# A change to a kernel

A Trainium2 kernel in raw Bass. Each change is traced through the code before it is run; then its result is given, and at the end why.

## The inputs

From the reference program:

~~~python
D_MODEL = 1024
BATCH = 1
SEQ = 256
DEPTH = 4
CHUNK = 64
N_MIXERS = 3
NORM_EPS = 1e-6
N_SUBLAYER_NORMS = 6
HG_EXPAND = 128
HG_HEADS = D_MODEL // HG_EXPAND
HG_F_DIM = HG_HEADS * HG_EXPAND
HG_V_DIM = D_MODEL // HG_HEADS
HG_BLOCK = 16
HG_MID = HG_BLOCK // 2
DA_HEAD_DIM = 64
DA_HEADS = D_MODEL // (2 * DA_HEAD_DIM)
DA_Q_BLOCK = 128
POOL_WINDOWS = (2, 4, 8, 16)
POOL_GROUPS = len(POOL_WINDOWS)
POOL_GROUP_DIM = D_MODEL // POOL_GROUPS
D_FF = 2816
N_A = (DEPTH + 2) // 3
N_B = (DEPTH + 1) // 3
N_C = DEPTH // 3
DEPTH_2 = 2
N_HYB = (DEPTH_2 + 1) // 2
N_REC = DEPTH_2 // 2
CONV_K = 4
D_SSM = D_MODEL
SSM_HEAD_DIM = 64
SSM_HEADS = D_SSM // SSM_HEAD_DIM
SSM_GROUPS = 2
SSM_STATE = 128
SSM_CONV_DIM = D_SSM + 2 * SSM_GROUPS * SSM_STATE
SSD_CHUNK = 128
FOX_HEAD_DIM = 128
FOX_HEADS = 8
D_FOX = FOX_HEADS * FOX_HEAD_DIM
Q_BLOCK = 128
HYB_IN = D_SSM + SSM_CONV_DIM + SSM_HEADS + 3 * D_FOX + FOX_HEADS
D_RNN = D_MODEL
RNN_BLOCKS = 8
RG_LRU_C = 8.0
def setup_inputs(seed=0):
    out = dict(first_inputs(seed))
    for name, value in second_inputs(seed + 1).items():
        if name != "x":
            out[name + "_2"] = value
    return out
def setup_inputs(seed=0):
    import zlib
    import numpy as np
    out = dict(_drawn_inputs(seed))
    spreads = {}
    factors = {'ssm_conv_b_2': 5.172,
     'ssm_d_2': 2.833,
     'ssm_norm_g_2': 10.138,
     'rec_b_a_2': 46.761,
     'rec_b_x_2': 21.878,
     'fox_b_f_2': 2.829}
    for name, (base, spread) in spreads.items():
        noise = np.random.default_rng([zlib.crc32(name.encode()), seed]).standard_normal(out[name].shape)
        drawn = base * np.exp(spread * noise) if base else spread * noise
        out[name] = __import__('jax').numpy.asarray(drawn.astype(out[name].dtype))
    for name, factor in factors.items():
        out[name] = (out[name] * factor).astype(out[name].dtype)
    return out
~~~

## The kernel

This version passes the check below. Parts that the changes do not touch are left out, as marked.

~~~python
import math
from contextlib import ExitStack
from functools import partial
import numpy as np
import concourse.bass as bass
import concourse.mybir as mybir
from concourse.alu_op_type import AluOpType as ALU
F32 = mybir.dt.float32
F32R = mybir.dt.float32r
I32 = mybir.dt.int32
ACT = mybir.ActivationFunctionType
AX_X = mybir.AxisListType.X
P = 128
T = 256
TT = T // P
D = 1024
KD = D // P
FF = 2816
KF = FF // P
PC = 256
SLOTS = 5
AHEAD = 4
PANEL = KD * PC
# ... lines 24 to 37 left out
FFN, HGRN, DIFF, POOL, HYB, REC = "ffn", "hgrn", "diff", "pool", "hyb", "rec"
class Segment:
    def __init__(self, name, panels, wide=0, reads=None, first_half=0, whole=False, tokens=(), parts=False):
        self.name, self.panels, self.wide, self.first_half = name, panels, wide, first_half
        self.whole, self.tokens, self.parts = whole, tokens, parts
        self.reads = panels - wide - (wide > 0) - len(tokens) if reads is None else reads
    def read(self, p):
        return self.r0 + p - self.wide - sum(t < p for t in self.tokens)
def build(nc, a, out):
# ... lines 47 to 54 stand in the diff
        subs.append(ffn(2 * l, g))
        if l % 3 == 0:
            j = l // 3
# ... lines 58 to 64 stand in the diff
        subs.append(ffn(2 * l + 1, g + 4))
    for l in range(2):
        g = VEC_GAIN2 + 6 * l
        subs.append(ffn(8 + 2 * l, g))
# ... lines 69 to 76 stand in the diff
                Segment("rec_gate_last", 3, reads=0, whole=True), out_proj("rec_out")]))
        subs.append(ffn(9 + 2 * l, g + 4))
    panels = reads = copies = fills = ffns = mixers = 0
    splits_before, whole_panels = [], set()
    log1ps = hgrns = token_mixers = token_panels = 0
    for n, s in enumerate(subs):
# ... lines 83 to 95 left out
        for seg in s["segs"]:
            seg.g0, seg.r0, seg.c0, seg.t0 = panels, reads, copies, token_panels
            copies += seg.reads if s["kind"] == FFN else 2 * (seg is s["segs"][0])
# ... lines 99 to 105 stand in the diff
    ctx = ExitStack()
    with ctx:
# ... lines 108 to 110 left out
        def sem(name):
            if name not in sems:
                sems[name] = ctx.enter_context(nc.semaphore(name))
            return sems[name]
        ones = sb("ones", [P, P])
        raw_offset = nc.sbuf_base
        raw = sb("raw", [P, SLOTS, PANEL])
        wlo = nc.alloc_sbuf_tensor_at("wlo", [P, SLOTS, PANEL], F32R, offset=raw_offset)
# ... lines 119 to 125 stand in the diff
        silu = sb("silu", [P, 2 * T])
# ... lines 127 to 134 left out
        MB = 10
# ... lines 136 to 147 left out
        skiprow = sb("skiprow", [P, SSM_H])
# ... lines 149 to 154 stand in the diff
        pm = ctx.enter_context(nc.psum_tensor("pm", [P, 4, 2 * T], F32))
        psum_stat = pm[:, 3, 0:T]
        token_stat = pm[:, 3, T:T + TT]
        in_banks = (pp[:, 0:2, :], pp[:, 2:4, :])
# ... lines 159 to 168 left out
        def landings(g):
            return 16 * (g // SLOTS + (g % SLOTS > 1))
# ... lines 171 to 188 left out
        R_GATE, R_X, R_CONV, R_R, R_I, R_A, R_A2, R_TH = (mix[:, b] for b in range(8))
# ... lines 190 to 241 left out
        def dve_rec(dve, s, read_out, split):
# ... lines 243 to 297 left out
            for t, q in enumerate(halves):
# ... lines 299 to 305 left out
                for p in (2 * t, 2 * t + 1):
                    dve.wait_ge(sem("rec_gelu"), p + 1)
                    q = slice(2 * p, 2 * p + 2)
                    v.tensor_tensor(R_A[:, q, :], R_R[:, q, :], R_GATE[:, q, :], ALU.mult).then_inc(sem("rec_gated"), 1)
            read_out(s["segs"][4], s)
        def pe_rec(pe, s, products, down_products, out_products, first_of, column_sums, keep_clock):
            products(s["segs"][0], xs, first=lambda: first_of(s), sums=lambda: column_sums(s), hook=lambda p: None)
            def gate_panel(g, p):
                slot = g % SLOTS
                pe.wait_ge(sem(f"raw_landed_{slot}"), landings(g))
# ... lines 316 to 328 left out
            pe.wait_ge(sem(f"raw_landed_{block % SLOTS}"), landings(block))
# ... lines 330 to 342 left out
            begin, rows, rest = out_products
            begin(s, 0)
            begin(s, 1)
# ... lines 346 to 357 stand in the diff
        P_OUT, P_RC, P_FIRST = mix[:, 4], mix[:, 5, 0:8, 0:PAD], mix[:, 6, 0:2, 0:PAD]
# ... lines 359 to 371 left out
        def dve_pool(dve, s, read_out, split):
# ... lines 373 to 381 left out
            def means(g):
# ... lines 383 to 392 left out
                first = slice(PAD, 2 * PAD)
                v.tensor_tensor(P_FIRST, src[:, :, first], P_RC[:, g:g + 1, :].to_broadcast([P, 2, PAD]), ALU.mult)
                dve.drain()
                v.tensor_tensor(P_OUT[:, tiles, 0:PAD], P_FIRST, u[:, :, first], ALU.subtract).then_inc(sem("pool_means"), 1)
# ... lines 397 to 405 left out
        def pe_pool(pe, s, products, down_products, out_products, first_of, column_sums, keep_clock):
            seg, order = s["segs"][1], (6, 7, 4, 5, 2, 3, 0, 1)
            begin, rows, rest = out_products
            products(s["segs"][0], xs, first=lambda: first_of(s), sums=lambda: column_sums(s), hook=lambda p: None)
            slot = seg.g0 % SLOTS
            pe.wait_ge(sem(f"raw_landed_{slot}"), landings(seg.g0))
            def group(n):
                g = 3 - n
                pe.wait_ge(sem("pool_means"), n + 1)
                for ft in range(2):
                    for t in range(2):
                        c = (2 * g + t) * PC + ft * P
                        e = nc.tensor.matmul(pm[:, g, ft * T:(ft + 1) * T], raw[:, slot, c:c + P], P_OUT[:, 2 * g + t, :],
                                             start=(t == 0), stop=(t == 1))
                e.then_inc(sem("group_done" if n < 3 else "panel_done"), 1)
            def scaled(k):
                pe.wait_ge(sem("pool_scaled"), 4 - k // 2)
# ... lines 423 to 437 stand in the diff
        AT_DEEP = dict(q=2, k=2, w=2, sq=2, r=2, vt=4, wT=4)
# ... lines 439 to 449 left out
        AT_PLAN = dict(
            pe={3: ["scores0"], 4: ["scores1"], 5: ["turn0", "scores2"], 6: ["turn1", "values0", "scores3"],
# ... lines 452 to 460 stand in the diff
                for name in AT_PLAN[engine].get(p, []):
                    step(name[:-1], int(name[-1]))
            return hook
        def pe_at_step(pe, s):
            mm, dg, t0 = nc.tensor.matmul, P // 2, s["segs"][0].t0
# ... lines 466 to 504 left out
        def act_at_step(act, scale):
            def step(name, n):
                if name == "exp":
                    act.wait_ge(sem("at_max"), n + 1)
                    sc = at_scores(n)
                    for qt in range(TT):
                        for g in range(2):
                            c = 2 * qt + g
                            e = nc.scalar.activation(sc[:, g, AT_QT[qt]], sc[:, g, AT_QT[qt]], ACT.Exp, scale=scale,
                                                     bias=at_col(n, c), accum_out=at_col(n, AT_SUM + c))
                    e.then_inc(sem("at_exp"), 1)
                elif name == "wT":
                    act.wait_ge(sem("at_turned"), n + 1)
                    if n >= 4:
                        act.wait_ge(sem("at_out"), n - 3)
                    nc.scalar.activation(flat_pair(at("wT", n))[:, 0:3 * P], pm[:, 2, 0:3 * P], ACT.Copy).then_inc(sem("at_wT"), 1)
# ... lines 521 to 526 stand in the diff
                    nc.scalar.activation(r, pm[:, at_sum_bank(n), :], ACT.Ln, bias=eps[:, 0:1], scale=1.0 / P)
                    act.drain()
                    nc.scalar.activation(r, r, ACT.Exp, scale=-0.5).then_inc(sem("at_rstd"), 1)
            return step
        def dve_at_step(dve, scale, bias, factor, second, norm_gain):
            v = nc.vector
            def step(name, n):
# ... lines 534 to 566 left out
                elif name == "norm":
# ... lines 568 to 573 stand in the diff
            step = act_at_step(act, DA_SCALE)
            steps_of = at_hook("act", step)
# ... lines 576 to 580 left out
            read_out(s["segs"][0], s, after_first=lambda: rstd(rpre[:, :], 2 * s["n"]), hook=hook,
# ... lines 582 to 590 stand in the diff
            lam_init = 0.8 - 0.6 * math.exp(-0.3 * s["layer"])
            slope = [2.0 ** (-8.0 * (hd + 1) / 8) for hd in range(8)]
            step = dve_at_step(dve, DA_SCALE, dist, lambda hd: -slope[hd] / DA_SCALE, small[:, 5:6], small[:, 6:7])
            steps_of = at_hook("dve", step)
# ... lines 595 to 610 left out
                steps_of(p)
# ... lines 612 to 642 stand in the diff
        def hg_slot(n):
# ... lines 644 to 656 left out
        HG_PANELS = [(name[0], int(name[1])) for name in "f0 q0 f1 q1 v0 f2 v1 q2 f3 v2 q3 v3 g0 g1 g2 g3".split()]
# ... lines 658 to 660 left out
        def hg_dst(p):
            kind, j = HG_PANELS[p]
# ... lines 663 to 752 left out
        def dve_hgrn(dve, s, read_out, split):
# ... lines 754 to 826 left out
            def gated(pair):
# ... lines 828 to 845 left out
        def pe_hgrn(pe, s, products, down_products, out_products, first_of, column_sums, keep_clock):
# ... lines 847 to 896 left out
            begin, rows, rest = out_products
# ... lines 898 to 902 left out
            products(s["segs"][0], xs, first=lambda: first_of(s), sums=lambda: column_sums(s), hook=hook)
            def gated(k):
# ... lines 905 to 917 stand in the diff
# ... lines 918 to 953 left out
# ... lines 954 to 960 stand in the diff
                 19: "weight5 difference6 tile4 wts1 max2 gated0", 20: "weight6 difference7 tile5 wts2 take0 max3",
                 21: "weight7 tile6 wts3 take1 max4 max5", 22: "tile7 take2 wts4 wts5 max6 max7"},
            pe={7: "columns", 9: "cb", 12: "turn_x", 13: "sums0", 14: "states sums1", 15: "off0 sums2 seg0", 16: "off1 sums3 seg1",
                17: "sums4 seg2 scores0", 18: "sums5 seg3 scores1", 19: "turn0 sums6 seg4 scores2",
                20: "turn1 sums7 out0 seg5 scores3", 21: "turn2 out1 seg6 scores4 scores5", 22: "turn3 out2 seg7 scores6 scores7"})
        H_LOG1P = (mix[:, 9, 0:2, :], mix[:, 9, 2:4, :], mix[:, 9, 4:6, :], mix[:, 9, 6:8, :])
        def hyb_hook(engine, first, step):
            def hook(p):
                for name in HYB_PLAN[engine].get(first + p, "").split():
                    step(name)
            return hook
# ... lines 972 to 975 left out
        def act_hyb(act, s, read_out, split, rstd):
# ... lines 977 to 1006 left out
            def numbered(name, n):
# ... lines 1008 to 1027 left out
                elif name == "wT":
                    act.wait_ge(sem("fox_weights_turned"), n + 1)
# ... lines 1030 to 1047 stand in the diff
            e_buf, w_buf, c_buf, ln_buf = H_LOG1P
            n_log = s["ls0"] + 1
            def step(name):
# ... lines 1051 to 1055 left out
                elif name == "rounding":
# ... lines 1057 to 1061 left out
                    v.tensor_tensor(c_buf, e_buf, c_buf, ALU.subtract).then_inc(sem("log1p_w"), 1)
# ... lines 1063 to 1081 left out
                elif name == "columns":
# ... lines 1083 to 1086 left out
                    v.tensor_tensor(H_DECAY, H_LAST, H_COLS[:, 2, :], ALU.subtract).then_inc(sem("hyb_decay_log"), 1)
# ... lines 1088 to 1125 left out
            def numbered(name, n):
# ... lines 1127 to 1144 left out
                elif name == "tile":
                    dve.wait_ge(sem("seg_out"), n + 1)
                    v.scalar_tensor_tensor(mix[:, 6, n, :], mix[:, 6, n, :], rec_col[:, 5, n:n + 1], pm[:, 3, T:2 * T], ALU.mult, ALU.add
                                           ).then_inc(sem("seg_out_read"), 1)
# ... lines 1149 to 1156 left out
                elif name == "max":
# ... lines 1158 to 1160 left out
                    v.tensor_tensor(fox(n)[:, 0:3 * P], pm[:, fox_bank(n), 0:3 * P], causal[:, :, :].rearrange("p n t -> p (n t)"),
                                    ALU.subtract).then_inc(sem("fox_scores_read"), 1)
# ... lines 1163 to 1168 left out
                elif name == "wts":
# ... lines 1170 to 1172 left out
                    for qt in range(TT):
                        x = fox(n)[:, FOX_QT[qt]]
# ... lines 1175 to 1190 stand in the diff
            begin, rows, rest = out_products
# ... lines 1192 to 1195 left out
            def turn(src, dst, signal):
                for b in range(4):
                    t, half = b // 2, b % 2
# ... lines 1199 to 1201 left out
            def step(name):
                if name == "columns":
                    pe.wait_ge(sem("hyb_scans"), 1)
                    for n, src in enumerate((H_DT, H_DT, H_ACS, H_ACS)):
                        nc.tensor.transpose(pm[:, 0, n * P:(n + 1) * P], src[:, chunk[n % 2]], ident[:, :])
                    mm(pm[:, 1, 0:SSM_H], H_ACS[:, P - 1:P].to_broadcast([P, P]), ident[:, 0:SSM_H], start=True, stop=True
                       ).then_inc(sem("hyb_cols"), 1)
                elif name == "cb":
                    pe.wait_ge(sem("hyb_silu"), 1)
                    for g in range(2):
                        nc.tensor.transpose(pm[:, 2, g * P:(g + 1) * P], B[g][:, chunk[0]], ident[:, :])
                        for c in range(TT):
                            e = mm(pm[:, 3, (2 * g + c) * P:(2 * g + c + 1) * P], B[g][:, chunk[c]], C[g][:, chunk[c]],
                                   start=True, stop=True)
                    e.then_inc(sem("hyb_cb"), 1)
                elif name == "turn_x":
                    pe.wait_ge(sem("hyb_silu"), 2)
                    pe.wait_ge(sem("hyb_cb_read"), 1)
                    turn(mix[:, 6], pm, "x_tokens")
                elif name == "states":
                    pe.wait_ge(sem("hyb_x"), 1)
                    for g in range(2):
                        e = mm(pm[:, 2 * g, :], H_BT[:, g * P:(g + 1) * P], H_XD[:, g * 512:(g + 1) * 512], start=True, stop=True)
                    e.then_inc(sem("hyb_states"), 1)
                else:
                    numbered(name[:-1], int(name[-1]))
            def numbered(name, n):
# ... lines 1229 to 1280 left out
                elif name == "out":
# ... lines 1282 to 1286 left out
                    mm(pm[:, 3, 0:P], v_tile[0], wT[:, 0:P], start=True, stop=True)
# ... lines 1288 to 1294 stand in the diff
                if heads:
                    pe.wait_ge(sem("fox_out_read"), heads)
# ... lines 1297 to 1305 stand in the diff
                step(name)
# ... lines 1307 to 1310 left out
                    e = mm(pm[:, 1, g * T:(g + 1) * T], ones[:, :], H_SQUARES[g][:, k, :], start=(k == 0), stop=(k == 3))
# ... lines 1312 to 1318 stand in the diff
        block = ctx.enter_context(nc.Block())
        @block.sync
        def _(sp):
            def load(slot, panel):
                sp.dma_start(raw[:, slot, :], a["weights"][panel]).then_inc(sem(f"raw_landed_{slot}"), 16)
            sp.dma_start(vec[:, :, :], a["vectors"]).then_inc(sem("vectors_loaded"), 16)
            for c in range(4):
                tiles = slice(2 * c, 2 * c + 2)
                sp.dma_start(h[:, tiles, :], a["x_by_feature"][:, tiles, :]).then_inc(sem(f"x_loaded_{c}"), 16)
                for g in range(2):
                    sp.dma_start(raw[:, g, quarter(c)], a["weights"][g][:, quarter(c)]).then_inc(sem(f"first_landed_{g}_{c}"), 16)
# ... lines 1330 to 1334 left out
            with sp.Fori(1, panels // SLOTS) as i:
                for slot in range(SLOTS):
                    sp.wait_ge(sem("panel_done"), SLOTS * i + (slot + 1 - SLOTS))
                    load(slot, SLOTS * i + slot)
            for panel in range(panels // SLOTS * SLOTS, panels):
                sp.wait_ge(sem("panel_done"), panel + 1 - SLOTS)
                load(panel % SLOTS, panel)
            for pair in range(4):
                q = slice(2 * pair, 2 * pair + 2)
                sp.wait_ge(sem("h_ready"), KD * (len(subs) - 1) + pair + 1)
# ... lines 1345 to 1378 left out
        def _(act):
            def split(g):
                if g >= panels or g in whole_panels:
                    return
                slot = g % SLOTS
                act.wait_ge(sem(f"raw_landed_{slot}"), landings(g))
                nc.scalar.activation(whi[:, slot, :], raw[:, slot, :], ACT.Copy).then_inc(sem("weights_hi"), 1)
# ... lines 1386 to 1411 left out
                                             ).then_inc(sem("x_hi"), 1)
# ... lines 1413 to 1423 left out
                                         ).then_inc(sem("x_hi"), 1)
# ... lines 1425 to 1442 left out
            def close_sublayer(s):
                seg, n, g = s["segs"][-1], s["n"], s["gain"] + 1
                banks = in_banks[1]
                for t, k in enumerate((KD - 2, KD - 1)):
                    if t == 0:
                        act.wait_ge(sem("last_tile_begun"), n + 1)
                    else:
                        act.wait_ge(sem("panel_done"), seg.g0 + seg.panels)
# ... lines 1451 to 1455 left out
            def copy_corr(banks, half):
                nc.scalar.activation(two(corr[:, half, :]), banks[:, :, T:2 * T], ACT.Copy).then_inc(sem("corr_copied"), 1)
            def ffn_in(s):
# ... lines 1459 to 1462 left out
                def hidden_of(j):
                    act.wait_ge(sem("hidden_ready"), f + j + 1)
                    nc.scalar.activation(hs[:, 2 * j:2 * j + 2, 0:T], two(hid[:, :]), ACT.Copy).then_inc(sem("hidden_hi"), 1)
# ... lines 1466 to 1488 left out
            def read_out(seg, s, after_first=None, hook=None, token_dst=None):
                closing = seg is s["segs"][-1]
                if closing:
# ... lines 1492 to 1502 stand in the diff
# ... lines 1503 to 1505 left out
                for p in range(seg.wide, seg.panels - closing):
# ... lines 1507 to 1545 left out
        def _(dve):
            v = nc.vector
            def split(g):
                if g >= panels or g in whole_panels:
                    return
                slot = g % SLOTS
                dve.wait_ge(sem("weights_hi"), splits_before[g] + 1)
                v.tensor_tensor(wlo[:, slot, :], raw[:, slot, :], whi[:, slot, :].bitcast(F32), ALU.subtract
                                ).then_inc(sem("weights_lo"), 1)
            def hi_of_tile_0(s):
                v.tensor_scalar(xs[:, 0, 0:T], h[:, 0, :], vec[:, 0, s["gain"]:s["gain"] + 1], None, ALU.mult)
# ... lines 1557 to 1559 left out
                    dve.wait_ge(sem("x_hi"), 7 * s["fill"] + k)
                v.scalar_tensor_tensor(xs[:, k, T:2 * T], h[:, k, :], vec[:, k, s["gain"]:s["gain"] + 1],
                                       xs[:, k, 0:T].bitcast(F32), ALU.mult, ALU.subtract).then_inc(sem("x_lo"), 1)
# ... lines 1563 to 1567 left out
            def input_squares(s, part):
                first, n = slice(0, 2), s["n"]
# ... lines 1570 to 1662 left out
                dve.drain()
# ... lines 1664 to 1669 stand in the diff
                            output_squares(s, 0)
# ... lines 1671 to 1675 left out
                for p in range(seg.wide, seg.panels - closing):
                    half, pair = (p + seg.first_half) % 2, p - seg.wide
# ... lines 1678 to 1688 left out
                    if opening and p < 2:
                        v.tensor_tensor(dst(p), t2[half], r2, ALU.mult).then_inc(sem("opened"), 1)
                    else:
                        dve.wait_ge(sem("panel_done"), seg.g0 + p + 1)
                        v.tensor_tensor(dst(p), in_banks[half][:, :, 0:T], r2, ALU.mult).then_inc(sem("panel_out"), 1)
# ... lines 1694 to 1722 left out
            for g in (1, 5):
                half = vec[:, :, 0:36].rearrange("p k (l s) -> p k l s", s=6)[:, :, :, g]
# ... lines 1725 to 1754 left out
        def _(pe):
# ... lines 1756 to 1770 left out
            def first_pair(seg, fill):
                g = seg.g0
                if fill:
                    pe.wait_ge(sem("weights_lo"), splits_before[g] + 2)
                if seg.r0:
                    pe.wait_ge(sem("panel_out"), seg.r0)
                def rows(k, outputs):
                    for part in ("whi", "wlo") if k == 0 else ("wlo", "whi"):
                        if part == "whi":
                            pe.wait_ge(sem("x_lo"), KD * fill + k + 1)
                        elif k:
                            pe.wait_ge(sem("x_hi"), (KD - 1) * fill + k)
                        for half, ft in outputs:
                            bank, slot, c = in_banks[half][:, ft, :], (g + half) % SLOTS, k * PC + ft * P
                            if part == "whi":
                                e = mm(bank, whi[:, slot, c:c + P], xs[:, k, :], start=(k == 0), stop=(k == KD - 1))
                            else:
                                e = mm(bank[:, 0:T], wlo[:, slot, c:c + P], xs[:, k, 0:T], start=False, stop=False)
                    return e
# ... lines 1790 to 1814 left out
            def token_parts_product(g, half):
                pe.wait_ge(sem("weights_lo"), splits_before[g] + 1)
                for t in range(TT):
                    for k in range(KD):
                        x_hi, x_lo = (xs[:, k, first + t * P:first + (t + 1) * P] for first in (0, T))
# ... lines 1820 to 1824 left out
                pe.wait_ge(sem("weights_lo"), splits_before[g] + 1)
# ... lines 1826 to 1831 left out
            def products(seg, x, first=None, hook=None, sums=None, whole_inputs=0):
                if first is not None:
                    first()
                    if hook is not None:
                        hook(0)
                        hook(1)
                for p in range(2 if first is not None else 0, seg.panels):
                    bank_free(seg, p)
                    if p in seg.tokens and seg.parts:
                        token_parts_product(seg.g0 + p, (p + seg.first_half) % 2)
                    elif p in seg.tokens:
                        pe.wait_ge(sem("x_whole"), whole_inputs)
                        token_product(seg.g0 + p, (p + seg.first_half) % 2)
                    else:
                        panel_product(seg.g0 + p, (p + seg.first_half) % 2, between=sums if p == 2 else None, summed=True)
                    if hook is not None:
                        hook(p)
# ... lines 1849 to 1854 left out
            def down_products(s, wide_rows, last_rows, wide_wait, last_wait):
                seg = s["segs"][-1]
                for p in range(seg.wide):
                    pe.wait_ge(sem("weights_lo"), splits_before[seg.g0 + p] + 1)
                    wide_wait(p)
                    for ft in range(KD):
                        if p == 0 and ft in (4, 6):
                            pe.wait_ge(sem("panel_out"), seg.r0 - (ft == 4))
# ... lines 1863 to 1868 left out
                for pair in range(4):
                    g = seg.g0 + seg.wide + pair
                    pe.wait_ge(sem("weights_lo"), splits_before[g] + 1)
# ... lines 1872 to 1881 left out
            def column_sums(s):
                pe.wait_ge(sem("squares_added"), 3 * s["n"] + 1)
                if s["tokens"]:
                    for t in range(TT):
                        mm(pm[:, 3, T + t:T + t + 1], sq[:, 0, t * P:(t + 1) * P], ones[:, 0:1], start=True, stop=True)
                mm(psum_stat, ones[:, :], sq[:, 0, :], start=True, stop=True).then_inc(sem("squares_summed"), 1)
# ... lines 1888 to 1890 left out
            def first_of(s):
                keep_clock(5 if s["n"] else 7)
                first_pair(s["segs"][0], s["fill"])
# ... lines 1894 to 1896 left out
            def output_sums(s):
                pe.wait_ge(sem("squares_added"), 3 * s["n"] + 3)
# ... lines 1899 to 1907 stand in the diff
                if last in s["segs"][-2].tokens:
# ... lines 1909 to 1915 stand in the diff
                    for p, ft in outputs:
                        e = out_product(s, x, p, ft, k, k == order[0], k == order[-1] and s["segs"][-1].panels == 4)
                        if k == order[-1] and ft == 1:
                            e.then_inc(sem("panel_done"), 1)
# ... lines 1920 to 1926 stand in the diff
                            e = out_product(s, x, p, ft, k, k == 0, k == KD - 1)
                        if p == 3 and ft == 0:
# ... lines 1929 to 1932 left out
            def long_out(s, head, tail, tail_ready):
# ... lines 1934 to 1953 stand in the diff
                            for k in range(KD):
                                e = half(pair, second, ft, k)
                            if ft == 1:
# ... lines 1957 to 1962 left out
            for s in subs:
                segs = s["segs"]
                if s["kind"] == FFN:
                    ffn_in(s)
                    f = s["ffn"] * (FF // PC)
                    down_products(s, range(14), range(14, KF), wide_wait=lambda w: pe.wait_ge(sem("hidden_lo"), f + w + 1),
                                  last_wait=lambda: pe.wait_ge(sem("hidden_lo"), f + FF // PC))
# ... lines 1970 to 1979 left out
def packed_weights(inputs):
# ... lines 1981 to 2010 left out
    parts = []
# ... lines 2012 to 2017 left out
    rows = np.zeros((NVEC, D), np.float32)
# ... lines 2019 to 2057 left out
~~~

## The check

Each version is built for the chip and then run in the instruction-level simulator with its race detector on. The run must end, and the outputs must be finite and agree with the reference within bounds. A version can fail by a data race, a semaphore race, a deadlock, NaN or inf, wrong values, a read of memory that it has not written, or a refusal by the build. The simulator fills memory that was never written with NaN and refuses most reads of bytes that still belong to an earlier tile.

## Change 1, to the kernel above

~~~diff
--- before.py
+++ after.py
@@ -47,8 +47,8 @@
     def ffn(n, gain):
         return dict(kind=FFN, gain=gain, segs=[
             Segment(f"ffn_in_{n}", 2 * FF // PC), Segment(f"ffn_out_{n}", 11, wide=7)])
-    def out_proj(name):
-        return Segment(name, D // PC, reads=0, whole=True)
+    def out_proj(name, parts=False):
+        return Segment(name, D // PC, reads=0, whole=True, parts=parts)
     subs = []
     for l in range(4):
         g = VEC_GAIN1 + 6 * l
@@ -58,7 +58,7 @@
             subs.append(dict(kind=HGRN, gain=g + 2, layer=l, j=j, segs=[
                 Segment(f"hgrn_in_{j}", 4 * D // PC, tokens=(4, 6, 9, 11), parts=True), out_proj(f"hgrn_out_{j}")]))
         elif l == 1:
-            subs.append(dict(kind=DIFF, gain=g + 2, layer=l, segs=[Segment("diff_in", 3 * D // PC, tokens=(4, 9, 10, 11)), out_proj("diff_out")]))
+            subs.append(dict(kind=DIFF, gain=g + 2, layer=l, segs=[Segment("diff_in", 3 * D // PC, tokens=(4, 9, 10, 11), parts=True), out_proj("diff_out", True)]))
         else:
             subs.append(dict(kind=POOL, gain=g + 2, segs=[
                 Segment("pool_in", D // PC), Segment("pool_group", 1, reads=0, whole=True), out_proj("pool_out")]))
@@ -69,8 +69,8 @@
         if l == 0:
             subs.append(dict(kind=HYB, gain=g + 2, segs=[
                 Segment("hyb_small_zx", 1 + (D + 1536) // PC),
-                Segment("hyb_qkv", 3 * D // PC, first_half=1, tokens=(0, 1, 10, 11)),
-                Segment("hyb_out", 2 * D // PC, reads=0, whole=True)]))
+                Segment("hyb_qkv", 3 * D // PC, first_half=1, tokens=(0, 1, 10, 11), parts=True),
+                Segment("hyb_out", 2 * D // PC, reads=0, whole=True, parts=True)]))
         else:
             subs.append(dict(kind=REC, gain=g + 2, segs=[
                 Segment("rec_x", 4), Segment("rec_gate_first", 1, reads=0, whole=True), Segment("rec_block", 1, reads=0, whole=True),
@@ -99,7 +99,7 @@
             token_panels += len(seg.tokens)
             for g in range(panels, panels + seg.panels):
                 splits_before.append(g - len(whole_panels) - min(g, 2))
-                if seg.whole or g - seg.g0 in seg.tokens and not seg.parts:
+                if (seg.whole or g - seg.g0 in seg.tokens) and not seg.parts:
                     whole_panels.add(g)
             panels += seg.panels
             reads += seg.reads
@@ -119,7 +119,9 @@
         whi = sb("whi", [P, SLOTS, PANEL], F32R)
         xs = sb("xs", [P, KD, 2 * T], F32R)
         h = sb("h", [P, KD, T])
+        y_offset = nc.sbuf_base
         y = sb("y", [P, KD, T])
+        yhi = nc.alloc_sbuf_tensor_at("yhi", [P, KD, T], F32R, offset=y_offset)
         corr = sb("corr", [P, 2, 2 * T])
         tsum = sb("tsum", [P, 2, 2 * T])
         gate = sb("gate", [P, 2 * T])
@@ -149,6 +151,7 @@
         mix_offset = nc.sbuf_base
         mix = sb("mix", [P, MB, KD, T])
         hs = nc.alloc_sbuf_tensor_at("hs", [P, KF, 2 * T], F32R, offset=mix_offset)
+        mixlo = nc.alloc_sbuf_tensor_at("mixlo", [P, MB, KD, T], F32R, offset=mix_offset)
         sq = mix[:, MB - 1]
         upd = mix[:, MB - 2]
         pp = ctx.enter_context(nc.psum_tensor("pp", [P, 4, 2 * T], F32))
@@ -346,12 +349,12 @@
             def gated(k):
                 pe.wait_ge(sem("rec_gated"), k // 2 + 1)
             pe.wait_ge(sem("rec_gate_out"), 3)
-            rows(s, R_A, range(4), ((0, 0), (0, 1)), range(KD), gated)
+            rows(s, (R_A,), range(4), ((0, 0), (0, 1)), range(KD), gated)
             pe.wait_ge(sem("rec_gate_out"), 4)
-            rows(s, R_A, range(4), ((1, 0), (1, 1)), range(KD), gated)
-            rows(s, R_A, range(4, KD), ((0, 0), (0, 1)), range(KD), gated)
-            rows(s, R_A, range(4, KD), ((1, 0), (1, 1)), range(KD), gated)
-            rest(s, R_A)
+            rows(s, (R_A,), range(4), ((1, 0), (1, 1)), range(KD), gated)
+            rows(s, (R_A,), range(4, KD), ((0, 0), (0, 1)), range(KD), gated)
+            rows(s, (R_A,), range(4, KD), ((1, 0), (1, 1)), range(KD), gated)
+            rest(s, (R_A,))
         PAD = 16
         P_U = mix[:, 0:2].rearrange("p b k t -> p (b k t)")[:, 0:KD * (PAD + T)].rearrange("p (k t) -> p k t", k=KD)
         P_W = [flat2(mix[:, 2 + n])[:, 0:2 * (PAD + T)].rearrange("p (k t) -> p k t", k=2) for n in range(2)]
@@ -423,15 +426,15 @@
             group(0)
             begin(s, 0)
             begin(s, 1)
-            rows(s, y, (6, 7), ((0, 0), (0, 1), (1, 0), (1, 1)), order, scaled)
+            rows(s, (y,), (6, 7), ((0, 0), (0, 1), (1, 0), (1, 1)), order, scaled)
             group(1)
             group(2)
-            rows(s, y, (4, 5), ((0, 0), (0, 1), (1, 0), (1, 1)), order, scaled)
-            rows(s, y, (2, 3), ((0, 0), (0, 1), (1, 0), (1, 1)), order, scaled)
+            rows(s, (y,), (4, 5), ((0, 0), (0, 1), (1, 0), (1, 1)), order, scaled)
+            rows(s, (y,), (2, 3), ((0, 0), (0, 1), (1, 0), (1, 1)), order, scaled)
             group(3)
-            rows(s, y, (0, 1), ((0, 0), (0, 1)), order, scaled)
-            rows(s, y, (0, 1), ((1, 0), (1, 1)), order, scaled)
-            rest(s, y)
+            rows(s, (y,), (0, 1), ((0, 0), (0, 1)), order, scaled)
+            rows(s, (y,), (0, 1), ((1, 0), (1, 1)), order, scaled)
+            rest(s, (y,))
         AT_QT = (slice(0, P), slice(P, 3 * P))
         AT_SUM, AT_REC = 4, 8
         AT_PANELS = [(name[0], int(name[1])) for name in "q0 k0 q1 k1 v0 q2 k2 q3 k3 v1 v2 v3".split()]
@@ -452,9 +455,9 @@
                 7: ["turn2", "values1", "scores4"], 8: ["turn3", "scores5"], 9: ["turn4", "sums0", "scores6"],
                 10: ["turn5", "values2", "values3", "scores7"], 11: ["turn6", "values4", "values5", "turn7"]},
             act={4: ["exp0"], 5: ["wT0", "exp1"], 6: ["wT1", "exp2"], 7: ["wT2", "exp3"], 8: ["wT3", "square0", "exp4"],
-                 9: ["wT4", "rstd0", "exp5"], 10: ["wT5", "exp6", "exp7"], 11: ["wT6", "square1", "wT7"]},
+                 9: ["wT4", "rstd0", "exp5"], 10: ["hi0", "wT5", "exp6", "exp7"], 11: ["wT6", "square1", "wT7"]},
             dve={3: ["max0"], 4: ["weights0", "max1"], 5: ["weights1", "max2"], 6: ["weights2", "max3"], 7: ["out0", "weights3", "max4"],
-                 8: ["weights4", "max5"], 9: ["weights5", "max6", "norm0"], 10: ["weights6", "out1", "max7", "weights7"],
+                 8: ["weights4", "max5"], 9: ["weights5", "max6", "norm0"], 10: ["weights6", "lo0", "out1", "max7", "weights7"],
                  11: ["out2"]})
         def at_hook(engine, step):
             def hook(p):
@@ -521,6 +524,9 @@
                 elif name == "square":
                     act.wait_ge(sem("at_out_read"), n + 1)
                     nc.scalar.activation(at("sq", n), mix[:, 0, 2 * n:2 * n + 2, :], ACT.Square).then_inc(sem("at_squares"), 1)
+                elif name == "hi":
+                    act.wait_ge(sem("at_normed"), n + 1)
+                    nc.scalar.activation(yhi[:, 2 * n:2 * n + 2, :], mix[:, 0, 2 * n:2 * n + 2, :], ACT.Copy).then_inc(sem("at_hi"), 1)
                 elif name == "rstd":
                     act.wait_ge(sem("at_sums"), n + 1)
                     r = flat_pair(at("r", n))
@@ -568,6 +574,11 @@
                     dve.wait_ge(sem("at_rstd"), n + 1)
                     o = mix[:, 0, 2 * n:2 * n + 2, :]
                     v.scalar_tensor_tensor(o, o, norm_gain, at("r", n), ALU.mult, ALU.mult).then_inc(sem("at_normed"), 1)
+                elif name == "lo":
+                    q = slice(2 * n, 2 * n + 2)
+                    dve.wait_ge(sem("at_hi"), n + 1)
+                    v.tensor_tensor(mixlo[:, 0, q, :], mix[:, 0, q, :], yhi[:, q, :].bitcast(F32), ALU.subtract
+                                    ).then_inc(sem("at_lo"), 1)
             return step
         DA_SCALE = 64 ** -0.5
         def act_diff(act, s, read_out, split, rstd):
@@ -582,9 +593,12 @@
                      token_dst=lambda p: flat_pair(at("vt", AT_PANELS[p][1])))
             step("rstd", 1)
             step("square", 2)
+            step("hi", 1)
             step("rstd", 2)
             step("square", 3)
+            step("hi", 2)
             step("rstd", 3)
+            step("hi", 3)
             read_out(s["segs"][1], s)
         def dve_diff(dve, s, read_out, split):
             v = nc.vector
@@ -612,31 +626,34 @@
             read_out(s["segs"][0], s, lambda p: at(*AT_PANELS[p]), hook=hook)
             step("norm", 1)
             step("out", 3)
+            step("lo", 1)
             step("norm", 2)
+            step("lo", 2)
             step("norm", 3)
+            step("lo", 3)
             read_out(s["segs"][1], s)
         def pe_diff(pe, s, products, down_products, out_products, first_of, column_sums, keep_clock):
             begin, rows, rest = out_products
             step = pe_at_step(pe, s)
-            products(s["segs"][0], xs, first=lambda: first_of(s), sums=lambda: column_sums(s), hook=at_hook("pe", step),
-                     whole_inputs=s["xw"] + 1)
+            products(s["segs"][0], xs, first=lambda: first_of(s), sums=lambda: column_sums(s), hook=at_hook("pe", step))
+            parts = yhi, mixlo[:, 0]
             def normed(k):
-                pe.wait_ge(sem("at_normed"), k // 2 + 1)
+                pe.wait_ge(sem("at_lo"), k // 2 + 1)
             everywhere = ((0, 0), (0, 1), (1, 0), (1, 1))
             begin(s, 0)
             begin(s, 1)
-            rows(s, mix[:, 0], (0,), everywhere, range(KD), normed)
+            rows(s, parts, (0,), everywhere, range(KD), normed)
             step("sums", 1)
             step("values", 6)
             step("values", 7)
-            rows(s, mix[:, 0], (1,), everywhere, range(KD), normed)
+            rows(s, parts, (1,), everywhere, range(KD), normed)
             step("sums", 2)
-            rows(s, mix[:, 0], (2, 3), everywhere, range(KD), normed)
+            rows(s, parts, (2, 3), everywhere, range(KD), normed)
             step("sums", 3)
-            rows(s, mix[:, 0], (4, 5), everywhere, range(KD), normed)
-            rows(s, mix[:, 0], (6, 7), ((0, 0), (0, 1)), range(KD), normed)
-            rows(s, mix[:, 0], (6, 7), ((1, 0), (1, 1)), range(KD), normed)
-            rest(s, mix[:, 0])
+            rows(s, parts, (4, 5), everywhere, range(KD), normed)
+            rows(s, parts, (6, 7), ((0, 0), (0, 1)), range(KD), normed)
+            rows(s, parts, (6, 7), ((1, 0), (1, 1)), range(KD), normed)
+            rest(s, parts)
         HG_LEVELS = (16, 32, 64, 128)
         HG_GROUPS = KD // 2
         HG_G, HG_O = mix[:, 0], mix[:, 1]
@@ -905,13 +922,13 @@
                 pe.wait_ge(sem("hgrn_gated"), n0 + k // 2 + 1)
             step("out", 3)
             begin(s, 0)
-            rows(s, HG_O, range(4), ((0, 0), (0, 1)), range(KD), gated)
+            rows(s, (HG_O,), range(4), ((0, 0), (0, 1)), range(KD), gated)
             step("sums", 3)
             begin(s, 1)
-            rows(s, HG_O, range(4), ((1, 0), (1, 1)), range(KD), gated)
-            rows(s, HG_O, range(4, KD), ((0, 0), (0, 1)), range(KD), gated)
-            rows(s, HG_O, range(4, KD), ((1, 0), (1, 1)), range(KD), gated)
-            rest(s, HG_O)
+            rows(s, (HG_O,), range(4), ((1, 0), (1, 1)), range(KD), gated)
+            rows(s, (HG_O,), range(4, KD), ((0, 0), (0, 1)), range(KD), gated)
+            rows(s, (HG_O,), range(4, KD), ((1, 0), (1, 1)), range(KD), gated)
+            rest(s, (HG_O,))
         FOX_SCALE = P ** -0.5
         SSM_HD = D // SSM_H
         N_ZX = 1 + (D + 1536) // PC
@@ -954,7 +971,7 @@
         HYB_PLAN = dict(
             act={1: "exp", 2: "tap0", 3: "ln tap1", 4: "tap2", 5: "tap3", 6: "tap4", 7: "tap5", 8: "decay silu_bc", 11: "silu_x", 12: "silu_z", 14: "states decay_of0",
                  15: "decay_of1 out_decay0", 16: "decay_of2 out_decay1", 17: "decay_of3", 18: "decay_of4 exps0",
-                 19: "wT0 decay_of5 exps1", 20: "wT1 decay_of6 exps2 square0", 21: "wT2 decay_of7 exps3", 22: "wT3 exps4 exps5"},
+                 19: "wT0 decay_of5 exps1", 20: "wT1 decay_of6 exps2 hi0 square0", 21: "wT2 decay_of7 hi1 exps3", 22: "wT3 hi2 exps4 exps5"},
             dve={1: "abs", 2: "rounding", 4: "steps", 5: "conv_bc0", 6: "conv_bc1", 7: "columns conv_x0", 8: "conv_x1", 9: "conv_x2", 10: "conv_x3", 11: "masked", 12: "x0 x1", 13: "decayed difference0",
                  14: "weight0 difference1", 15: "weight1 difference2 off0 tile0", 16: "weight2 difference3 off1 tile1",
                  17: "weight3 difference4 tile2 max0", 18: "weight4 difference5 tile3 wts0 max1",
@@ -1030,18 +1047,24 @@
                     if n >= 2:
                         act.wait_ge(sem("fox_out"), n - 1)
                     nc.scalar.activation(fox_turned(n)[:, 0:3 * P], pm[:, 2, 0:3 * P], ACT.Copy).then_inc(sem("fox_wT"), 1)
+                elif name == "hi":
+                    act.wait_ge(sem("fox_out"), n + 1)
+                    nc.scalar.activation(yhi[:, n, :], pm[:, 3, 0:T], ACT.Copy).then_inc(sem("fox_hi"), 1)
                 elif name == "square":
                     act.wait_ge(sem("hyb_gated"), n + 1)
                     nc.scalar.activation(H_SQUARES[n], mix[:, 6, 4 * n:4 * n + 4, :], ACT.Square).then_inc(sem("hyb_squares"), 1)
             read_out(s["segs"][0], s, after_first=lambda: rstd(rpre[:, :], 2 * s["n"]), hook=hyb_hook("act", 0, step))
             read_out(s["segs"][1], s, hook=hyb_hook("act", N_ZX, step),
                      token_dst=lambda p: fox_values((0, 1, 10, 11).index(p)))
-            for name in "wT4 exps6 wT5 exps7 wT6 square1 wT7".split():
+            for name in "wT4 hi3 exps6 wT5 hi4 exps7 wT6 hi5 square1 wT7 hi6 hi7".split():
                 step(name)
             act.wait_ge(sem("hyb_sums"), 1)
             nc.scalar.activation(corr[:, 0, :], pm[:, 1, :], ACT.Ln, bias=eps[:, 0:1], scale=1.0 / 512)
             act.drain()
             nc.scalar.activation(corr[:, 0, :], corr[:, 0, :], ACT.Exp, scale=-0.5).then_inc(sem("hyb_rstd"), 1)
+            for k in range(KD):
+                act.wait_ge(sem("hyb_normed"), k + 1)
+                nc.scalar.activation(xs[:, k, 0:T], mix[:, 6, k, :], ACT.Copy).then_inc(sem("hyb_hi"), 1)
             read_out(s["segs"][2], s)
         def dve_hyb(dve, s, read_out, split):
             v = nc.vector
@@ -1175,16 +1198,26 @@
                         e = v.tensor_scalar(x, x, fox_col(n, FOX_TOP + qt), None, ALU.mult)
                     e.then_inc(sem("fox_weights"), 1)
                 elif name == "take":
-                    dve.wait_ge(sem("fox_out"), n + 1)
-                    v.tensor_copy(mix[:, 3, n, :], pm[:, 3, 0:T]).then_inc(sem("fox_out_read"), 1)
+                    dve.wait_ge(sem("fox_hi"), n + 1)
+                    v.tensor_tensor(mixlo[:, 3, n, :], pm[:, 3, 0:T], yhi[:, n, :].bitcast(F32), ALU.subtract
+                                    ).then_inc(sem("fox_out_read"), 1)
             read_out(s["segs"][0], s, hyb_dst, hook=hyb_hook("dve", 0, step))
             read_out(s["segs"][1], s, hyb_qk, hook=hyb_hook("dve", N_ZX, step))
             for name in "take3 wts6 take4 wts7 gated1 take5 take6 take7".split():
                 step(name)
             dve.wait_ge(sem("hyb_rstd"), 1)
-            for k in range(KD):
+            def normed(k):
                 v.scalar_tensor_tensor(mix[:, 6, k, :], mix[:, 6, k, :], vec[:, k, VEC_SSM_NORM:VEC_SSM_NORM + 1],
                                        corr[:, 0, k // 4 * T:k // 4 * T + T], ALU.mult, ALU.mult).then_inc(sem("hyb_normed"), 1)
+            def low(k):
+                dve.wait_ge(sem("hyb_hi"), k + 1)
+                v.tensor_tensor(xs[:, k, T:2 * T], mix[:, 6, k, :], xs[:, k, 0:T].bitcast(F32), ALU.subtract
+                                ).then_inc(sem("hyb_lo"), 1)
+            normed(0)
+            for k in range(1, KD):
+                normed(k)
+                low(k - 1)
+            low(KD - 1)
             read_out(s["segs"][2], s)
         def pe_hyb(pe, s, products, down_products, out_products, first_of, column_sums, keep_clock):
             mm = nc.tensor.matmul
@@ -1288,7 +1321,7 @@
                     mm(pm[:, 3, P:T], v_tile[0], wT[:, P:2 * P], start=True, stop=False)
                     mm(pm[:, 3, P:T], v_tile[1], wT[:, 2 * P:3 * P], start=False, stop=True).then_inc(sem("fox_out"), 1)
                 elif name == "rows":
-                    rows(s, mix[:, 3], (n,), ((0, 0), (0, 1), (1, 0), (1, 1)), range(KD), taken)
+                    rows(s, (yhi, mixlo[:, 3]), (n,), ((0, 0), (0, 1), (1, 0), (1, 1)), range(KD), taken)
             def out_bank_free(tiles, heads):
                 if tiles:
                     pe.wait_ge(sem("seg_out_read"), tiles)
@@ -1297,9 +1330,9 @@
             def taken(h):
                 pe.wait_ge(sem("fox_out_read"), h + 1)
             def normed(k):
-                pe.wait_ge(sem("hyb_normed"), k + 1)
+                pe.wait_ge(sem("hyb_lo"), k + 1)
             products(s["segs"][0], xs, first=lambda: first_of(s), sums=lambda: column_sums(s), hook=hyb_hook("pe", 0, step))
-            products(s["segs"][1], xs, hook=hyb_hook("pe", N_ZX, step), whole_inputs=s["xw"] + 1)
+            products(s["segs"][1], xs, hook=hyb_hook("pe", N_ZX, step))
             begin(s, 0)
             begin(s, 1)
             for name in "turn4 out3 rows0 turn5 out4 rows1 turn6 out5 rows2 turn7 out6 rows3 out7".split():
@@ -1312,7 +1345,7 @@
             e.then_inc(sem("hyb_sums"), 1)
             for n in range(4, KD):
                 numbered("rows", n)
-            rest(s, mix[:, 3], mix[:, 6], normed)
+            rest(s, (yhi, mixlo[:, 3]), (xs[:, :, 0:T], xs[:, :, T:2 * T]), normed)
         ACT_MIX = {HGRN: act_hgrn, DIFF: act_diff, POOL: act_pool, HYB: act_hyb, REC: act_rec}
         DVE_MIX = {HGRN: dve_hgrn, DIFF: dve_diff, POOL: dve_pool, HYB: dve_hyb, REC: dve_rec}
         PE_MIX = {HGRN: pe_hgrn, DIFF: pe_diff, POOL: pe_pool, HYB: pe_hyb, REC: pe_rec}
@@ -1492,11 +1525,22 @@
                     nc.scalar.preload_act_table_set("natural_log_exp_and_others")
                 if seg.whole:
                     long = seg.panels > 4
+                    if seg.parts:
+                        split(seg.g0 + 3)
+                        if long:
+                            split(seg.g0 + 4)
                     for p in range(3):
                         act.wait_ge(sem("panel_done"), seg.g0 + ((3, 4, 6)[p] if long else p + 1))
                         square_output(s, p)
                         scale_output(s, p)
-                        if not long or p:
+                        if seg.parts and long and p < 2:
+                            split(seg.g0 + 5 + p)
+                            if p:
+                                split(seg.g0 + 7)
+                        elif seg.parts and long:
+                            split(seg.g0 + seg.panels)
+                            split(seg.g0 + seg.panels + 1)
+                        elif not long or p:
                             split(seg.g0 + seg.panels + p - long)
                     if long:
                         split(seg.g0 + seg.panels + 2)
@@ -1664,6 +1708,9 @@
             def read_out(seg, s, dst=None, hook=None, early=None):
                 opening, closing = seg is s["segs"][0], seg is s["segs"][-1]
                 if seg.whole:
+                    if seg.parts:
+                        for p in range(3, seg.panels):
+                            split(seg.g0 + p)
                     for p in range(3):
                         split(seg.g0 + seg.panels + p)
                         if p == 1:
@@ -1899,9 +1946,21 @@
                 mm(psum_stat, ones[:, :], sq[:, 4, :], start=False, stop=False)
                 pe.wait_ge(sem("last_squares"), 2 * s["n"] + 2)
                 mm(psum_stat, ones[:, :], sq[:, 7, :], start=False, stop=True).then_inc(sem("squares_summed"), 1)
+            def out_weights(seg, g):
+                if seg.parts:
+                    pe.wait_ge(sem("weights_lo"), splits_before[g] + 1)
+                else:
+                    pe.wait_ge(sem(f"raw_landed_{g % SLOTS}"), landings(g))
+            def out_tile(bank, g, c, x, k, start, stop):
+                if len(x) == 1:
+                    return mm(bank, raw[:, g % SLOTS, c:c + P], x[0][:, k, :], start=start, stop=stop)
+                x_hi, x_lo = x[0][:, k, :], x[1][:, k, :]
+                mm(bank, whi[:, g % SLOTS, c:c + P], x_hi, start=start, stop=False)
+                mm(bank, whi[:, g % SLOTS, c:c + P], x_lo, start=False, stop=False)
+                return mm(bank, wlo[:, g % SLOTS, c:c + P], x_hi, start=False, stop=stop)
             def out_product(s, x, p, ft, k, start, stop):
                 g, c = s["segs"][-1].g0 + p, k * PC + ft * P
-                return mm(in_banks[p % 2][:, ft, 0:T], raw[:, g % SLOTS, c:c + P], x[:, k, :], start=start, stop=stop)
+                return out_tile(in_banks[p % 2][:, ft, 0:T], g, c, x, k, start, stop)
             def out_begin(s, p):
                 g = s["segs"][-1].g0 + p
                 last = s["segs"][-2].panels - 2 + p
@@ -1909,7 +1968,7 @@
                     pe.wait_ge(sem("tokens_out"), s["segs"][-2].t0 + s["segs"][-2].tokens.index(last) + 1)
                 else:
                     pe.wait_ge(sem("panel_out"), s["segs"][-1].r0 - 1 + p)
-                pe.wait_ge(sem(f"raw_landed_{g % SLOTS}"), landings(g))
+                out_weights(s["segs"][-1], g)
             def out_rows(s, x, ks, outputs, order, ready):
                 for k in ks:
                     ready(k)
@@ -1920,7 +1979,7 @@
             def out_rest(s, x):
                 g0 = s["segs"][-1].g0
                 for p in range(2, 4):
-                    pe.wait_ge(sem(f"raw_landed_{(g0 + p) % SLOTS}"), landings(g0 + p))
+                    out_weights(s["segs"][-1], g0 + p)
                     pe.wait_ge(sem("output_scaled"), 4 * s["n"] + p - 1)
                     for ft in range(2):
                         for k in range(KD):
@@ -1934,20 +1993,24 @@
                 seg = s["segs"][-1]
                 def half(pair, second, ft, k):
                     g = seg.g0 + (2 * second + pair if pair < 2 else 2 * pair + second)
-                    c = k * PC + ft * P
-                    return mm(in_banks[pair % 2][:, ft, 0:T], raw[:, g % SLOTS, c:c + P], (head, tail)[second][:, k, :],
-                              start=(k == 0 and second == 0), stop=(k == KD - 1 and second == 1))
+                    return out_tile(in_banks[pair % 2][:, ft, 0:T], g, k * PC + ft * P, (head, tail)[second], k,
+                                    k == 0 and second == 0, k == KD - 1 and second == 1)
                 for pair in range(2):
-                    pe.wait_ge(sem(f"raw_landed_{(seg.g0 + 2 + pair) % SLOTS}"), landings(seg.g0 + 2 + pair))
-                    for ft in range(2):
-                        for k in range(KD):
-                            tail_ready(k)
+                    out_weights(seg, seg.g0 + 2 + pair)
+                for k in range(KD - 2):
+                    tail_ready(k)
+                    for pair in range(2):
+                        for ft in range(2):
+                            half(pair, 1, ft, k)
+                for pair in range(2):
+                    for k in (KD - 2, KD - 1):
+                        tail_ready(k)
+                        for ft in range(2):
                             e = half(pair, 1, ft, k)
                     e.then_inc(sem("panel_done"), 1)
                 for pair in range(2, 4):
                     for n in range(2):
-                        g = seg.g0 + 2 * pair + n
-                        pe.wait_ge(sem(f"raw_landed_{g % SLOTS}"), landings(g))
+                        out_weights(seg, seg.g0 + 2 * pair + n)
                     pe.wait_ge(sem("output_scaled"), 4 * s["n"] + pair - 1)
                     for ft in range(2):
                         for second in range(2):
~~~

### Trace

1. Hunks, in order.
 - `out_proj` takes `parts`; `diff_in`, `diff_out`, `hyb_qkv`, `hyb_out` get `parts=True`.
 - `whole_panels` now excludes every parts panel, so `splits_before`, `weights_hi` and `weights_lo` counts change.
 - `yhi` (F32R) is laid over `y`; `mixlo` (F32R) over `mix`.
 - REC, POOL, HGRN: the input becomes a one-element tuple.
 - DIFF: ACT `hi` (sem `at_hi`) writes `yhi`; DVE `lo` (sem `at_lo`) writes `mixlo[:, 0]`; PE waits `at_lo`; `whole_inputs` is dropped.
 - HYB ACT: `hi` reads `pm[:, 3, 0:T]` into `yhi`, sem `fox_hi`; after rstd it writes `xs` high halves, sem `hyb_hi`.
 - HYB DVE: `take` waits `fox_hi` and writes `mixlo[:, 3]`; `low` writes `xs` low halves, sem `hyb_lo`.
 - HYB PE: rows and rest take pairs.
 - ACT and DVE `read_out` of whole segments gain splits.
 - PE: `out_weights`, `out_tile`, and a reordered `long_out`.

2. Split order, 4-panel case (`diff_out`). DVE of a whole segment goes on with `split(seg.g0 + seg.panels + p)` for p 0 to 2, so a segment is entered with panels 0 to 2 already split. The new DVE loop `range(3, seg.panels)` adds panel 3. ACT adds `split(seg.g0 + 3)`, then falls to `elif not long or p`, giving panels+0, +1, +2. Both engines visit each g once, in order. PE's `out_weights` for g0+3 wants `splits_before + 1`, which that DVE split supplies.

3. Does the 8-panel case (`hyb_out`) deadlock? ACT splits 3 and 4 first. Panel 4 is loaded after `panel_done >= g0`, true once `hyb_qkv` is finished. At p=0 ACT waits g0+3, which `long_out` gives after pair 0 (rows gave panels 0 and 1). It then splits 5, loaded after g0+1. At p=1 it waits g0+4 and splits 6 and 7, whose loads need g0+2 and g0+3. PE pair 2 needs panels 4 and 5, both split by then; pair 3 needs 6 and 7, whose splits need only g0+4. p=2 waits g0+6, reached after pair 2. The DVE splits 3 to 7 wait only on those ACT splits. No cycle is visible; the bodies of `square_output` and `scale_output` are left out.

4. Is a `whi` slot overwritten early? Panel 5 shares g0's slot; its raw lands only after `panel_done >= g0+1`, so panel 0's products are complete. This closes.

5. DIFF. `norm0` on DVE at 9 increments `at_normed`; `hi0` at ACT 10 waits for 1; `lo0` at DVE 10 waits for `at_hi` 1. `lo` overwrites the normed tile in place, elementwise, after ACT has read it; the ACT `square` of that pair lies earlier, through `at_squares`, sums and rstd. PE waits `at_lo` k//2+1. In the tail, ACT runs `hi1` after DVE `norm1`, and DVE `lo1` follows `out3`. `out3` needs PE values 6 and 7, which PE issues after `rows (0,)`, and those need only `lo0`. No cycle shows. POOL already feeds `y` to the same kind of whole output segment, so its closing code does not overwrite `y` while it is still being read. Other uses of `y` in HYB and DIFF are in left-out lines.

6. HYB tail in `xs`. The `xs` writes wait `hyb_normed`, which follows `hyb_rstd`, which follows the PE `hyb_sums` issued after all `xs` products. DVE `low(k)` waits `hyb_hi` k+1; PE waits `hyb_lo` k+1. With `normed(0)` first and then `normed(k)`, `low(k-1)`, no wait is circular.

7. HYB `hi` reads PSUM bank `pm[:, 3]`. Previously only DVE read it: `tile` reads `pm[:, 3, T:2 * T]` and `take` read `pm[:, 3, 0:T]`. PE writes both halves: `out` at 0:T and, by what `tile` reads after `seg_out`, `seg` at T:2T. `out_bank_free(tiles, heads)` makes PE wait on `seg_out_read` and `fox_out_read`; its call sites are left out. Question: can `seg` write the bank while `hi` reads it?

8. The plan at 20. PE: "turn1 sums7 out0 seg5 scores3", so `seg5` is issued after `out0`. DVE: "weight6 difference7 tile5 wts2 take0 max3", so `tile5` precedes `take0`. `tile5` waits `seg_out` >= 6, which only the sixth seg, `seg5`, can bring. If `seg5` waited for `fox_out_read` >= 1, which comes only from `take0`, PE and DVE would wait on each other, and the version before the change could not have finished. So the left-out call in `seg5` does not wait for `take0`. The same holds at 21 ("out1 seg6" against "tile6 wts3 take1") and 22 ("out2 seg7" against "tile7 take2").

9. So the old order for head 0 was: PE `out0`, PE `seg5`, then DVE `tile5` (after `seg_out` 6), then DVE `take0`. DVE program order kept the 0:T read behind `seg5`'s write, although `take` itself waited only on `fox_out`.

10. The new reader is on ACT: `act.wait_ge(sem("fox_out"), n + 1)` and then a read of `pm[:, 3, 0:T]`. `fox_out` reaches 1 when `out0` completes, before `seg5` has necessarily written anything. ACT's list is "wT1 decay_of6 exps2 hi0 square0". `wT1` waits `fox_weights_turned` 2, from `turn1`, ahead of `out0`. The waits of `decay_of6` and `exps2` are left out, but their names pair with `difference6` and `max2`, placed at DVE 19, before `tile5`. No printed wait makes ACT observe `seg_out` 6 before `hi0`.

11. Thus ACT's read of columns 0:T and PE's `seg5` write of columns T:2T in the same bank are unordered; ACT's read and DVE's `tile5` read of that bank are unordered too. Disjoint columns do not help: the Trainium skill's PSUM page says any two engines on one bank and quadrant at once raise `PSUM_COLLISION`, with reads against reads included. Both accesses cover all 128 partitions, so quadrants do not separate them.

12. Is the other direction guarded? `take0` waits `fox_hi` before it signals `fox_out_read`, so a later PE write that waits for that signal is behind `hi0`. Only the segs issued directly after `out0`, `out1` and `out2` are exposed. After `seg7` the bank is used by `out` alone, with `hi` and `take` ordered.

13. Weighing: splits, slots and the in-place `mixlo` writes close on printed lines. The fault met first is `hi0` to `hi2` against `seg5` to `seg7` (and `tile5` to `tile7`) in bank 3. The missing order rests on the printed plan and the printed wait of `tile`; what stays uncertain is an ordering wait inside the left-out ACT steps. The forecast is a PSUM bank conflict reported as a data race.

Verdict before the run: it fails with a data race (chance of passing: 17 in 100).

### Result

The version failed with a data race.

~~~text
PsumBankConflict: PSUM bank conflict (core 0): Activation READ(pm) and the earlier PE WRITE(pm) both use PSUM bank 7, partitions 0-31, and nothing orders them: the earlier instruction is PE instruction #14013 and engine Activation is only synchronized with PE instructions through #14011.
Prior Instruction I-24448 :  PE Matmult out=[dt.float32@pm_set+1920:[[2048, 64], [1, 128]]] in=[dt.float32@mix_set+17792:[[20480, 128], [1, 128]], dt.float32@mix_set+3712:[[20480, 128], [1, 64]]] start_tensor_calc=True stop_tensor_calc=True tile_size=(128, 64) tile_position=(0, 0) 
Current Instruction I-2943 : ACT Activation wait:S[fox_out]>=1 out=[dt.float32r@yhi_50_set:[[2048, 128], [1, 256]]] in=[dt.float32@pm_set+1536:[[2048, 128], [1, 256]], 0, 1, 0] func=ActivationFunctionType.Copy  update:S[fox_hi]++1
~~~

## Trying a fix

Steps 9 to 11 found it: `hi0` waits only for `fox_out` 1, while a later PE write, #14013, uses bank 7, which is `pm[:, 3]`; ACT knows PE through #14011. Waiting for `seg_out_read` n + 6, capped at 8, orders both `seg` and `tile`.

~~~diff
--- before.py
+++ after.py
@@ -1050,4 +1050,5 @@
                 elif name == "hi":
                     act.wait_ge(sem("fox_out"), n + 1)
+                    act.wait_ge(sem("seg_out_read"), min(n + 6, KD))
                     nc.scalar.activation(yhi[:, n, :], pm[:, 3, 0:T], ACT.Copy).then_inc(sem("fox_hi"), 1)
                 elif name == "square":
~~~

`tile5` to `tile7` stand before `take0` to `take2` on DVE, and the later DVE wait for `exps3` stays behind `tile6`, so no printed cycle forms. The increments all come from DVE in order, so the counts are safe. The risks are a left-out split or copy that ACT issues after its hook but DVE needs before it, and an unseen use of `y` in HYB. The eight-panel tail has not yet been reached. Chance of passing: 66 in 100.

The patched version passed the check.

The run confirms that this one wait is enough for the check; it was not run on a chip. The patch cures the fault: `hi0` to `hi2` now come after `seg5` to `seg7` and `tile5` to `tile7`, and the ACT work behind each of them waits with it. From `hi3` on the wait adds nothing, since `hi2` has already waited for 8. The forecast's DVE wait for `exps3` and its claim about all increments rest partly on left-out lines. No other printed place shows the slip.

## Why change 1 failed

Before the change, `take0` read these columns behind `tile5` in DVE program order, and `tile5` had waited for `seg_out` 6, so the `seg5` write was over. The change adds a read of the same columns on ACT, and that read does not have this order.

The deciding rule, one bank and quadrant for one engine at a time, is in the Trainium skill's PSUM page; it adds that colliding readers mostly get wrong data. A chip is exposed whenever the two accesses overlap.

The trace in hindsight. The forecast was right, and by the real cause. Steps 8 to 11 decided it: the plan order, the bare `fox_out` wait, and the shared bank. The reported matmul writes 64 partitions (`[[2048, 64], [1, 128]]`), a part of the `seg5` write that step 11 speaks of; `tile` reads `pm[:, 3, T:2 * T]`, all 128 partitions, so `seg5` as a whole has to write them. Steps 7 and 12 list too few users of the bank: `cb` writes all of `pm[:, 3]`, and `psum_stat` lies in it too; neither is the write in the message. The doubt left in step 13, an ordering wait inside the left-out ACT steps, is settled by "only synchronized with PE instructions through #14011". Steps 3, 5, 10 and 12 leaned in part on left-out lines; the patched version bears out that no deadlock follows. The second clash that step 11 named, ACT's `hi` against DVE's `tile` read, is closed in the patched version too: `seg_out_read` comes from `tile` itself.

To carry over. When a PSUM read moves to another engine or is added there, list every wait the old engine had passed in program order, and check that the new reader is ordered against every access by another engine to the same bank and quadrant, not only to its own columns.
